# A change to a kernel

A Trainium2 kernel in raw Bass. Each change is traced through the code before it is run; then its result is given, and at the end why.

## The inputs

From the reference program:

~~~python
D_MODEL = 2048
BATCH = 1
SEQ = 256
DEPTH = 2
N_META = 16
CHUNK = 64
Q_BLOCK = 128
NORM_EPS = 1e-6
A_HEADS = 8
A_HEAD_DIM = 128
A_Q_RANK = 512
A_KV_RANK = 256
IDX_HEADS = 16
IDX_DIM = 64
TOPK_MAX = 256
TOPK_FRAC = 4
B_HEADS = 8
B_HEAD_DIM = 128
CONV_K = 4
C_HEADS = 8
C_QK_DIM = 256
C_V_DIM = 512
ROT_BASE = 10000.0
D_FF = -(-8 * D_MODEL // (3 * 256)) * 256
A_WIDTH = A_HEADS * A_HEAD_DIM
B_WIDTH = B_HEADS * B_HEAD_DIM
HY_IN_SIZES = (A_Q_RANK, A_KV_RANK, IDX_DIM, IDX_HEADS, 3 * B_WIDTH, B_WIDTH, B_HEADS, B_HEADS)
HY_IN_COLS = sum(HY_IN_SIZES)
C_QK_WIDTH = C_HEADS * C_QK_DIM
C_V_WIDTH = C_HEADS * C_V_DIM
RET_IN_SIZES = (C_QK_WIDTH, C_QK_WIDTH, C_V_WIDTH, C_V_WIDTH)
RET_IN_COLS = sum(RET_IN_SIZES)
N_EVEN = (DEPTH + 1) // 2
N_ODD = DEPTH // 2
kernel_name = 'hybrid_dsa_gdn_retention_trunk'
_drawn_inputs = setup_inputs
def setup_inputs(seed: int = 0) -> dict:
    key = jax.random.key(seed)
    keys = iter(jax.random.split(key, 32))
    f32 = jnp.float32
    def normal(shape, scale):
        return jax.random.normal(next(keys), shape, f32) * scale
    def gain(shape):
        return 1.0 + normal(shape, 0.02)
    ne, no = N_EVEN, N_ODD
    a_log = jnp.log(jax.random.uniform(next(keys), (ne, B_HEADS), f32, 1.0, 16.0))
    dt = jnp.exp(jax.random.uniform(next(keys), (ne, B_HEADS), f32,
                                    math.log(1e-3), math.log(1e-1)))
    return {
        'x': normal((BATCH, SEQ, D_MODEL), 1.0),
        'meta_tokens': normal((N_META, D_MODEL), 1.0),
        'mix_norm_pre': gain((DEPTH, D_MODEL)),
        'mix_norm_post': gain((DEPTH, D_MODEL)),
        'ffn_norm_pre': gain((DEPTH, D_MODEL)),
        'ffn_norm_post': gain((DEPTH, D_MODEL)),
        'hy_w_in': normal((ne, D_MODEL, HY_IN_COLS), D_MODEL ** -0.5),
        'dsa_q_norm': gain((ne, A_Q_RANK)),
        'dsa_w_uq': normal((ne, A_Q_RANK, A_WIDTH), A_Q_RANK ** -0.5),
        'dsa_w_qidx': normal((ne, A_Q_RANK, IDX_HEADS * IDX_DIM), A_Q_RANK ** -0.5),
        'dsa_kv_norm': gain((ne, A_KV_RANK)),
        'dsa_w_ukv': normal((ne, A_KV_RANK, 2 * A_WIDTH), A_KV_RANK ** -0.5),
        'dsa_kidx_norm': gain((ne, IDX_DIM)),
        'gdn_conv_w': normal((ne, CONV_K, 3 * B_WIDTH), CONV_K ** -0.5),
        'gdn_a_log': a_log,
        'gdn_dt_bias': dt + jnp.log(-jnp.expm1(-dt)),
        'gdn_o_norm': gain((ne, B_HEAD_DIM)),
        'hy_w_out': normal((ne, A_WIDTH + B_WIDTH, D_MODEL), (A_WIDTH + B_WIDTH) ** -0.5),
        'ret_w_in': normal((no, D_MODEL, RET_IN_COLS), D_MODEL ** -0.5),
        'ret_w_out': normal((no, C_V_WIDTH, D_MODEL), C_V_WIDTH ** -0.5),
        'ffn_w_gate': normal((DEPTH, D_MODEL, D_FF), D_MODEL ** -0.5),
        'ffn_w_up': normal((DEPTH, D_MODEL, D_FF), D_MODEL ** -0.5),
        'ffn_w_down': normal((DEPTH, D_FF, D_MODEL), D_FF ** -0.5),
    }
def setup_inputs(seed=0):
    import zlib
    import numpy as np
    out = dict(_drawn_inputs(seed))
    spreads = {}
    factors = {'ffn_norm_post': 2.968, 'dsa_kv_norm': 4.69, 'gdn_o_norm': 8.0}
    for name, (base, spread) in spreads.items():
        noise = np.random.default_rng([zlib.crc32(name.encode()), seed]).standard_normal(out[name].shape)
        drawn = base * np.exp(spread * noise) if base else spread * noise
        out[name] = jnp.asarray(drawn.astype(out[name].dtype))
    for name, factor in factors.items():
        out[name] = (out[name] * factor).astype(out[name].dtype)
    return out
~~~

## The kernel

This version passes the check below. Parts that the changes do not touch are left out, as marked.

~~~python
from contextlib import ExitStack
import numpy as np
import concourse.bass as bass
from concourse import mybir
F32 = mybir.dt.float32
F32R = mybir.dt.float32r
ACT = mybir.ActivationFunctionType
ALU = mybir.AluOpType
AX = mybir.AxisListType
P = 128
D = 2048
META = 16
SEQ = 256
T = META + SEQ
KC = D // P
DFF = 5632
HEADS = 8
EPS = 1e-6
BLK = [(0, 128), (128, 128), (256, 16)]
ROW = [(0, 128), (128, 256), (384, 272)]
ROWS_W = 656
TOPK = 64
IDX_HEADS = 16
IDX_DIM = 64
CH = 91
NCH = 3
LP = CH * NCH
LEVELS = 7
# ... lines 29 to 35 stand in the diff
MASKED = -1.0e30
NONCAUSAL = -3.0e38
TAKEN = -3.4e38
TAKEN_EDGE = -3.3e38
def stage_table():
# ... lines 41 to 97 left out
        self.sem, self.names = sem, names.split()
    def after(self, name, rnd=0):
        return rnd * len(self.names) + (self.names.index(name) + 1)
def trunk(nc, a, out):
    ctx = ExitStack()
    st = stage_table()
    with ctx:
        def sb(name, shape, dt=F32, c=ctx):
            return c.enter_context(nc.sbuf_tensor(name, shape, dt))
        def sem(name):
            return ctx.enter_context(nc.semaphore(name))
# ... lines 109 to 119 left out
        ident = sb("ident", [P, P])
# ... lines 121 to 130 left out
        with ExitStack() as first:
# ... lines 132 to 137 left out
            kidx = sb("kidx", [P, T], F32, first)
            bias = sb("bias", [P, ROWS_W], F32, first)
# ... lines 140 to 159 left out
            state = sb("state", [P, P], F32, first)
            v_new = sb("v_new", [CH, NCH, P], F32, first)
            kd_last = sb("kd_last", [CH, NCH], F32, first)
            top8 = sb("top8", [P, 8], F32, first)
            mx = sb("mx", [P, 3], F32, first)
# ... lines 165 to 172 stand in the diff
            mid_lo = sb("mid_lo", [P, 32 * SEQ], F32R, second)
            ffn_g = sb("ffn_g", [P, 2, T], F32, second)
            ffn_m = sb("ffn_m", [P, 2, T], F32, second)
            rope = sb("rope", [P, 2, T], F32, second)
            lg = sb("lg", [P, HEADS], F32, second)
# ... lines 178 to 183 left out
        def carve(cursor, shape):
            n = int(np.prod(shape[1:]))
            part = flat[0:shape[0], cursor[0]:cursor[0] + n]
            cursor[0] += n
            assert cursor[0] <= KC * T
            return part if len(shape) == 2 else part.rearrange("p (x y) -> p x y", x=shape[1])
        q_some = [gate[:, 0:2 * P], v_h[:, 1:3, :].rearrange("p c t -> p (c t)")]
        q_last = state[:, :]
        c1 = [0]
        lat = carve(c1, [P, 8, T])
        c2 = [0]
        at = carve(c2, [CH, NCH, CH])
        at_l = carve(c2, [CH, NCH, CH])
        qk = carve(c2, [CH, NCH, CH])
        tm = carve(c2, [CH, NCH, CH])
        tt = carve(c2, [CH, NCH, CH])
        ym = carve(c2, [CH, NCH, CH])
        kbg = carve(c2, [CH, NCH, P])
        kd = carve(c2, [CH, NCH, P])
        vb = carve(c2, [CH, NCH, P])
        wneg = carve(c2, [P, LP])
        c3 = list(c2)
        gb8 = carve(list(c2), [HEADS, 2, LP])
        qk_sq = carve(list(c2), [P, 2, T])
        q_h = carve(c3, [P, T])
# ... lines 209 to 214 stand in the diff
        ret_s = carve(c4, [P, REL_W])
        v_rows = carve(c4, [P, 2, 512])
        v_tail = carve(c4, [P, 4, 32])
        v_tail_rows = carve(c4, [P, P])
        v_t = carve(c4, [P, T])
        ret_g = carve(c4, [P, 4, SEQ])
        ps = ctx.enter_context(nc.psum_tensor("ps", [P, 8, 512], F32))
        BK_SUM, BK_D0, BK_D1, BK_0, BK_1, BK_2, BK_3 = 2, 2, 3, 4, 5, 6, 7
# ... lines 223 to 251 left out
                   "scan0 scan1 scan2 two_hi two_lo widx cols01 cols3")
        dots = sem("dots")
        relued = sem("relued")
        scored = sem("scored")
        packed = sem("packed")
# ... lines 257 to 262 stand in the diff
        DV = Steps(sem("dsa_dve"), "scored maxed recips y_lo")
        DA = Steps(sem("dsa_act"), "vt exped probs values turned y_hi")
        GP = Steps(sem("gdn_pe"), "spread scores turned tm0 "
                   + " ".join(f"y{i} z{i} zt{i}" for i in range(1, LEVELS - 1))
                   + f" y{LEVELS - 1} zt{LEVELS - 1} w v0 k0 v1 k1 v2 o2")
        GA = Steps(sem("gdn_act"), "ln rnorm decayed decmat tm0 "
                   + " ".join(f"y{i}" for i in range(1, LEVELS)) + " w vn0 vn1 vn2")
        GV = Steps(sem("gdn_dve"), "select kq kb arg masked mats at0 tt0 rows "
# ... lines 271 to 281 left out
        RA = Steps(sem("ret_act"), "dmask vr0 vr1 k_tail vr2 vr3 g0 g1 osq g2 rooted g3 y_hi")
# ... lines 283 to 302 left out
        def _(sp):
# ... lines 304 to 311 left out
            sp.dma_start(ident[:], a["ident"]).then_inc(const_in, 16)
# ... lines 313 to 318 left out
            def load(slot, width, src, piece):
                sp.wait_ge(lo_ready, 2 * (piece - 1))
                sp.dma_start(raw[:, slot, 0:width], src).then_inc(piece_in[slot], 16)
# ... lines 322 to 369 left out
            for k0, k1 in ((0, 4), (4, 8), (8, 12), (12, 14), (14, 16)):
                sp.wait_ge(h_ready, 3 * KC + k1)
                sp.dma_start(out[:, k0:k1, :], h[:, k0:k1, META:T]).then_inc(out_done, 16)
# ... lines 373 to 378 left out
        def square_slot(norm, k):
            part = [ffn_g, ffn_m][k // 2 % 2] if norm else [sq, conv_acc][k // 2 % 2]
            return part[:, k % 2, FROM[norm]:T]
        @block.tensor
        def _(pe):
# ... lines 384 to 416 left out
            def keep_warm(n):
                for _ in range(n):
                    mm(ps[:, BK_2, 0:P], ones[:], ident[:], True, True)
            def sum_all(norm, t0):
                pe.wait_ge(summed, KC * norm + KC - 2)
                pe.wait_ge(r_ready, norm)
                for b, (c, _) in enumerate(token_blocks(norm)):
                    mm(ps[:, BK_SUM + b, 0:1], sq_sum[:, c:c + P], ones[:, 0:1], True, False)
                pe.wait_ge(squared, KC * norm + KC - 1)
                for b, (c, _) in enumerate(token_blocks(norm)):
# ... lines 427 to 429 left out
                for b, (c, _) in enumerate(token_blocks(norm)):
# ... lines 431 to 434 left out
                for b, (c, n) in enumerate(token_blocks(norm)):
                    last = mm(ps[:, BK_3, c:c + n], r_col[0:n, b:b + 1].to_broadcast([n, P]), ident[0:n, 0:n],
# ... lines 437 to 528 left out
            def part(i, s, k0, k1, ahead=None, quarter=None):
# ... lines 530 to 533 left out
                elif k0 == 0:
                    open_tile(piece + s, tile + s)
                last = multiply(ps[:, s % 2, 0:T], s % 2, k0, k1 - k0, lambda k: x_hi[:, k0 + k],
                                lambda k: x_lo[:, k0 + k], k0 == 0, k1 == KC, piece=piece + s, ahead=ahead)
                if k1 == KC:
                    last.then_inc(products, 1)
            def index_pair(i, slot):
                for c in INDEX_AT.get((i, slot), ()) if isinstance(i, int) else ():
# ... lines 542 to 545 left out
                    bank = BK_D0 + c % 2
                    if c < FOLD0:
                        half = slice(IDX_DIM * (c % 2), IDX_DIM * (c % 2) + IDX_DIM)
                        if c < LAST2:
                            o, q, keys = ps[:, bank, 0:P], q_some[c // 4][half, c // 2 % 2 * P:c // 2 % 2 * P + P], P
                            pe.wait_ge(packed, 4 * (c // 2) + 4)
                        else:
                            o, q, keys = ps[:, bank, 0:T], q_last[half, :], T
                            pe.wait_ge(packed, 16)
                        mm(o, q, kidx[half, 0:keys], True, True).then_inc(dots, 1)
                    elif c == FOLD0:
                        pe.wait_ge(scored, scored_after(LAST2 - 1))
                        last = mm(ps[0:64, bank, 0:P], fold[:, 26:90], v_h[:, 0, :], True, True)
                        last.then_inc(dots, 1)
                    elif c == FOLD2:
                        pe.wait_ge(LV.sem, LV.after("widx"))
                        pe.wait_ge(relued, FOLD0)
                        for q in range(2):
                            last = mm(ps[0:16, bank, 0:T], fold_w[:, q, :], dsa_s[:, q * T:(q + 1) * T], q == 0, q == 1)
                        last.then_inc(dots, 1)
                    else:
                        n_head = c - FULL1
                        half = slice(IDX_DIM * (n_head % 2), IDX_DIM * (n_head % 2) + IDX_DIM)
                        mm(ps[:, bank, 0:2 * P], q_index[half, n_head // 2, P:2 * P], kidx[half, 0:2 * P], True, True
# ... lines 570 to 574 left out
            def dsa_kv(i, bank=BK_D0):
                piece, _, tile, _ = dsa_at(i)
                open_tile(piece + 1, tile + 1)
                multiply(ps[:, 1, 0:T], 1, 0, 2, lambda k: ckv_hi[:, k, 0:T], lambda k: ckv_lo[:, k, 0:T]
                         ).then_inc(products, 1)
                multiply(ps[:, bank, 0:T], 1, 2, 2, lambda k: ckv_hi[:, k, 0:T], lambda k: ckv_lo[:, k, 0:T]
# ... lines 581 to 614 stand in the diff
                pe.wait_ge(DV.sem, DV.after("y_lo", i))
            def c(n):
                return slice(n * CH, (n + 1) * CH)
            def out_sum(i):
                pe.wait_ge(FA.sem, FA.after("o", i))
                mm(ps[:, BK_1, 0:T], ones[:], o_sq, True, True).then_inc(FP.sem, 1)
            def gdn_sums(i):
                pe.wait_ge(gdn_squared, i + 1)
                for w in range(2):
                    if isinstance(i, int) and i == 0:
                        last = mm(ps[:, BK_0 + w, 0:T], ones[:], kq[:, 2 + w, 0:T], True, True)
                    else:
                        last = mm(ps[:, BK_D0 + w, 0:T], ones[:], qk_sq[:, w], True, True)
# ... lines 628 to 632 left out
            def gdn_scores(i):
                pe.wait_ge(GV.sem, GV.after("kb", i))
# ... lines 635 to 639 left out
            def gdn_turn(i):
# ... lines 641 to 643 left out
                for n in range(NCH):
                    nc.tensor.transpose(ps[0:CH, BK_2, n * P:(n + 1) * P], kq[:, 0, c(n)], ident[:])
                for n in range(NCH):
                    last = nc.tensor.transpose(ps[0:CH, BK_3, n * P:(n + 1) * P], qkv[:, 2, c(n)], ident[:])
                last.then_inc(GP.sem, 1)
            def gdn_tm0(i):
                pe.wait_ge(GV.sem, GV.after("tt0", i))
                for n in range(NCH):
                    last = nc.tensor.transpose(ps[0:CH, BK_0, c(n)], tt[:, n], ident[0:CH, 0:CH])
# ... lines 653 to 717 left out
            def mixer_body(i, g, f, d):
# ... lines 719 to 729 left out
                part(i, 0, 0, 4, quarter=d)
                if d is not None:
                    pe.wait_ge(lo_ready, 2 * head_at(i)[0] + 1)
                if first:
                    gdn_sums(g)
                    columns()
                    part(i, 0, 4, 6)
# ... lines 737 to 739 left out
                if not first:
                    part(i, 0, 4, 6)
# ... lines 742 to 744 left out
                part(i, 0, 6, early)
                gdn_scores(g)
                index_pair(i, 2)
                if early < 12:
                    part(i, 0, early, 12)
                gdn_turn(g)
                index_pair(i, 3)
                part(i, 0, 12, 16)
                part(i, 1, 0, 4)
                gdn_tm0(g)
                index_pair(i, 4)
                part(i, 1, 4, 8)
                gdn_y(g, 1)
                part(i, 1, 8, 10)
                gdn_z(g, 1)
                index_pair(i, 5)
                part(i, 1, 10, 11)
                gdn_y(g, 2)
                part(i, 1, 11, 13)
                gdn_z(g, 2)
                index_pair(i, 6)
                part(i, 1, 13, 14)
                gdn_y(g, 3)
                part(i, 1, 14, 16)
                gdn_z(g, 3)
                index_pair(i, 7)
                part(i, 2, 0, 1)
                gdn_y(g, 4)
                part(i, 2, 1, 3)
# ... lines 774 to 777 left out
                part(i, 2, 3, 5, lambda: gdn_y_ready(g, 5))
                gdn_y(g, 5, False)
                part(i, 2, 5, 7, lambda: gdn_z_ready(g, 5))
                gdn_z(g, 5, False)
                index_pair(i, 9)
                part(i, 2, 7, 9, lambda: gdn_y_ready(g, 6))
# ... lines 784 to 786 left out
                part(i, 2, 9, 11, lambda: gdn_z_ready(g, 6))
                gdn_z(g, 6, False)
                index_pair(i, 10)
                part(i, 2, 11, 12)
                gdn_w(g)
                index_pair(i, 11)
                part(i, 2, 12, 14)
                gdn_v(g, 0)
                part(i, 2, 14, 16)
                gdn_o(g, 0)
                index_pair(i, 12)
                part(i, 3, 0, 3)
                gdn_v(g, 1)
                index_pair(i, 13)
                part(i, 3, 3, 6)
                gdn_o(g, 1)
                index_pair(i, 14)
                part(i, 3, 6, 9)
                gdn_v(g, 2)
                index_pair(i, 15)
                part(i, 3, 9, 12)
# ... lines 808 to 815 left out
                part(i, 3, 12, 16)
            part(0, 0, 0, 8)
            pe.wait_ge(LA.sem, LA.after("squared"))
            for k in range(4):
                mm(ps[:, BK_D1, 0:T], ones[:], q_index[:, k], k == 0, k == 3)
# ... lines 821 to 823 left out
            part(0, 0, 8, 16)
            for b in range(2):
                nc.tensor.transpose(ps[:, BK_3, 16 * b:16 * b + 16], lat[0:16, 7, b * P:(b + 1) * P], ident[0:16, 0:16])
            pe.wait_ge(LV.sem, LV.after("pairs"))
            mm(ps[:, BK_3, 32:34], v_h[0:16, 1, :], fold[0:16, 24:26], True, True).then_inc(LP_.sem, 1)
            part(0, 1, 0, 16)
            part(0, 2, 0, 16)
            part(0, 3, 0, 16)
# ... lines 832 to 839 left out
            def columns():
                pe.wait_ge(LV.sem, LV.after("scan2"))
                for w in range(2):
                    for n in range(NCH):
                        c0 = (w * NCH + n) * HEADS
                        last = nc.tensor.transpose(ps[0:CH, BK_2, c0:c0 + HEADS], gb8[:, w, n * CH:(n + 1) * CH],
                                                   ident[0:HEADS, 0:HEADS])
# ... lines 847 to 851 left out
            def mix(n, k0, k1):
                piece, _, tile, _ = LAST_AT[f"mix{n}"]
                if k0 == 0:
                    open_tile(piece, tile)
                last = multiply(ps[:, tile % 2, 0:T], piece % 2, k0, k1 - k0, lambda k: y_hi[:, EARLY_K[k0 + k]],
                                lambda k: y_lo[:, EARLY_K[k0 + k]], k0 == 0, k1 == len(EARLY_K), piece=piece)
# ... lines 858 to 935 left out
            pe.wait_ge(DV.sem, DV.after("y_lo", HEADS - 1))
# ... lines 937 to 975 left out
            def ret_round(i, norm=None):
# ... lines 977 to 991 left out
                for kb, (c0, q0, nq) in enumerate(RROW):
                    k0, nk = BLK[kb]
                    for c in range(2):
                        mm(ps[0:nk, BK_D0, c0:c0 + nq], k_rot[:, c, k0:k0 + nk], q_rot[:, c, q0:q0 + nq],
                           c == 0, c == 1)
                for c in range(2):
                    last = mm(ps[:, BK_D0, 400:416], k_tail[:, c], q_rot[:, c, SEQ - 16:SEQ], c == 0, c == 1)
# ... lines 999 to 1002 left out
                for b in range(2):
                    o = ps[:, BK_0 + b, :].rearrange("p (j t) -> p j t", j=2)
                    for j in range(2):
                        for kb, (c0, q0, nq) in enumerate(RROW):
                            mm(o[:, j, q0:q0 + nq], v_rows[:, kb, (2 * b + j) * P:(2 * b + j + 1) * P],
                               ret_s[:, c0:c0 + nq], j == 0 and kb == 0, False)
# ... lines 1009 to 1025 left out
        def _(act):
            def split_hi(nth, width, piece, signals, step=1, parts=(0, 1)):
                if 0 in parts:
                    act.wait_ge(piece_in[piece % 2], 16 * nth)
                for b, (cut, count) in enumerate(halves(width)):
# ... lines 1031 to 1034 left out
                    nc.scalar.activation(w_hi[:, piece % 2, cut], raw[:, piece % 2, cut],
                                         ACT.Copy).then_inc(hi_ready, count)
# ... lines 1037 to 1047 left out
            def square(norm, k, slot, src, src_ready, ready_at):
# ... lines 1049 to 1054 left out
                nc.scalar.activation(sq[:, slot, t0:T], src[:, ds1(k), t0:T], ACT.Square).then_inc(squared, 1)
            def weigh(norm, k):
                t0 = FROM[norm]
                done = nc.scalar.activation(u[:, ds1(k), t0:T], u[:, ds1(k), t0:T], ACT.Copy,
# ... lines 1059 to 1061 left out
            def take_root(norm, dst):
# ... lines 1063 to 1069 left out
                nc.scalar.activation(dst[:, cut], sums, ACT.Sqrt, scale=1.0 / D, bias=eps_col[:, 0:1]
# ... lines 1071 to 1073 left out
            def fill_x(norm, loaded, after=None):
                t0 = FROM[norm]
                def high(k):
                    nc.scalar.activation(x_hi[:, k, t0:T], h[:, k, t0:T], ACT.Copy, scale=gains[:, norm, k:k + 1]
# ... lines 1078 to 1132 left out
            def split_head(i, s, parts=(0, 1)):
                piece, sig, _, loads = head_at(i)
                w = 4 * P if s == 4 and not (isinstance(i, int) and i < LAG - 1) else FULL
                for p in parts:
# ... lines 1137 to 1145 left out
                    nc.scalar.activation(w_hi[:, s % 2, cut], raw[:, s % 2, cut], ACT.Copy).then_inc(hi_ready, count)
# ... lines 1147 to 1166 left out
            for r, (bank, width) in enumerate(((BK_D1, 4 * P), (BK_0, 2 * P), (BK_1, P))):
                last = nc.scalar.activation(kq[:, 1 + r, 0:T], ps[:, bank, 0:T], ACT.Sqrt, scale=1.0 / width,
                                            bias=eps_col[:, 0:1])
# ... lines 1170 to 1172 left out
            nc.scalar.activation(cq_hi[:], lat[:, 0:4], ACT.Copy).then_inc(LA.sem, 1)
            act.wait_ge(LV.sem, LV.after("norm_kv"))
            nc.scalar.activation(ckv_hi[:, :, 0:T], lat[:, 4:6], ACT.Copy).then_inc(LA.sem, 1)
            split_head(0, 3)
            split_head(0, 4)
            def take_index(t):
                act.wait_ge(products, INDEX_Q[1] + t + 1)
                act.wait_ge(drained, INDEX_Q[2] + t)
                nc.scalar.activation(q_index[:, t], ps[:, t % 2, 0:T], ACT.Copy).then_inc(drained, 1)
# ... lines 1182 to 1193 left out
            nc.scalar.activation(gsel[:, 1, 0:T], gsel[:, 1, 0:T], ACT.Ln, bias=eps_col[0:HEADS, 1:2]).then_inc(LA.sem, 1)
# ... lines 1195 to 1198 left out
            def index_pair(i, slot):
                for c in INDEX_AT.get((i, slot), ()) if isinstance(i, int) else ():
                    bank, at0 = BK_D0 + c % 2, T * (c % 2)
                    act.wait_ge(dots, c + 1)
                    if c == FOLD0:
                        nc.scalar.activation(p_t[0:64, 0:P], ps[0:64, bank, 0:P], ACT.Copy).then_inc(relued, 1)
                    elif c == FOLD2:
                        nc.scalar.activation(p_t[64:80, 0:T], ps[0:16, bank, 0:T], ACT.Copy).then_inc(relued, 1)
                    else:
                        keys = P if c < LAST2 else T if c < FOLD0 else 2 * P
                        if 2 <= c < FOLD0 or c >= FULL1 + 2:
                            act.wait_ge(scored, scored_after(c - 2))
                        nc.scalar.activation(dsa_s[:, at0:at0 + keys], ps[:, bank, 0:keys], ACT.Relu
# ... lines 1212 to 1222 left out
                if f is not None:
                    act.wait_ge(FV.sem, FV.after("om1", f))
                nc.scalar.activation(gate[:], r_post[:], ACT.Silu).then_inc(CA.sem, 1)
            def dsa_vt(i, bank=BK_D0):
                act.wait_ge(products, dsa_at(i)[1] + 3)
# ... lines 1228 to 1253 stand in the diff
                nc.scalar.activation(y_hi[:, ds1(i), :], ps[:, BK_D1, 0:T], ACT.Copy).then_inc(DA.sem, 1)
            def gdn_square(i):
                act.wait_ge(CA.sem, CA.after("silu1", i))
                to = kq[:, 2:4, 0:T] if isinstance(i, int) and i == 0 else qk_sq
                nc.scalar.activation(to, qkv[:, 0:2, 0:T], ACT.Square).then_inc(gdn_squared, 1)
            def gdn_ln(i):
                act.wait_ge(gdn_summed, i + 1)
                bank = BK_0 if isinstance(i, int) and i == 0 else BK_D0
                nc.scalar.activation(kq[:, 2:4, 0:T], ps[:, bank:bank + 2, 0:T], ACT.Ln, bias=eps_col[:, 0:1]
# ... lines 1263 to 1273 left out
            def gdn_tm0(i):
                act.wait_ge(GP.sem, GP.after("tm0", i))
                nc.scalar.activation(tm.rearrange("p n t -> p (n t)"), ps[0:CH, BK_0, 0:LP], ACT.Copy
                                     ).then_inc(GA.sem, 1)
            def gdn_y(i, l):
                act.wait_ge(GP.sem, GP.after(f"y{l}", i))
                if l >= WHOLE:
                    z, m = 1 << l, min(1 << l, CH - (1 << l))
                    nc.scalar.activation(ym[z:z + m, :, 0:z],
                                         ps[0:m, BK_1, 0:NCH * z].rearrange("p (n t) -> p n t", n=NCH), ACT.Copy
                                         ).then_inc(GA.sem, 1)
                    return
                nc.scalar.activation(ym.rearrange("p n t -> p (n t)"), ps[0:CH, BK_1, 0:LP], ACT.Copy
                                     ).then_inc(GA.sem, 1)
            def gdn_w(i):
                act.wait_ge(GP.sem, GP.after("w", i))
                nc.scalar.activation(wneg, ps[:, BK_1, 0:LP], ACT.Copy, scale=-1.0).then_inc(GA.sem, 1)
            def gdn_v(i, n):
                act.wait_ge(GP.sem, GP.after(f"v{n}", i))
                nc.scalar.activation(v_new[:, n], ps[0:CH, BK_3, n * P:(n + 1) * P], ACT.Copy).then_inc(GA.sem, 1)
            def out_take(i):
# ... lines 1295 to 1297 left out
                nc.scalar.activation(o_m, ps[:, BK_0, 0:T], ACT.Copy, scale=lat_gain[:, 7:8])
                nc.scalar.activation(o_sq, ps[:, BK_0, 0:T], ACT.Square).then_inc(FA.sem, 1)
            def out_ln(i):
                act.wait_ge(FP.sem, FP.after("osum", i))
                nc.scalar.activation(o_sq, ps[:, BK_1, 0:T], ACT.Ln, scale=1.0 / P, bias=eps_col[:, 0:1]
# ... lines 1303 to 1306 left out
            def out_y(i):
                act.wait_ge(FV.sem, FV.after("om1", i))
                apart()
                nc.scalar.activation(y_hi[:, ds1(i + HEADS), :], o_m, ACT.Copy).then_inc(FA.sem, 1)
            def mixer_body(i, g, f, d):
# ... lines 1312 to 1317 left out
                if d is not None:
# ... lines 1319 to 1321 left out
                    nc.scalar.activation(w_hi[:, 0, 0:4 * P], raw[:, 0, 0:4 * P], ACT.Copy).then_inc(quarter_hi, 1)
                    nc.scalar.activation(w_hi[:, 0, 4 * P:8 * P], raw[:, 0, 4 * P:8 * P], ACT.Copy
# ... lines 1324 to 1398 left out
            def split_last(name, width, parts=(0, 1), second=0):
                piece = LAST_AT[name][0] + second
                for p in parts:
# ... lines 1402 to 1407 left out
                    nc.scalar.activation(w_hi[:, piece % 2, cut], raw[:, piece % 2, cut], ACT.Copy
# ... lines 1409 to 1495 left out
            def ffn(layer, norm):
                w = T - FROM[norm]
                for half in range(2):
# ... lines 1499 to 1501 left out
                    def mid_hi_of(j, slot):
                        act.wait_ge(mid_ready, HALF * n + j + 1)
                        apart()
                        nc.scalar.activation(mid_hi[:, bass.ds(j * w, w)], ffn_m[:, slot, 0:w], ACT.Copy
# ... lines 1506 to 1527 left out
            def ret_y(i):
                act.wait_ge(RV.sem, RV.after("y", i))
                apart()
                nc.scalar.activation(mid_hi[:, bass.ds(i * 4 * SEQ, 4 * SEQ)],
                                     ret_sq[:].rearrange("p j t -> p (j t)"), ACT.Copy).then_inc(RA.sem, 1)
            def ret_round(i, last):
# ... lines 1534 to 1543 left out
                for s in range(12):
# ... lines 1545 to 1571 left out
                    if s == 11:
                        silu_g(2)
                        act.wait_ge(RP.sem, RP.after("osum", i))
                        nc.scalar.activation(ret_r[:], ps[:, BK_2, 0:SEQ], ACT.Sqrt, scale=1.0 / (4 * P),
                                             bias=eps_col[:, 0:1]).then_inc(RA.sem, 1)
# ... lines 1577 to 1585 left out
        def _(dve):
            V = nc.vector
            def split_lo(slot, width, piece, start=0, end=2):
                for b, (cut, count) in enumerate(halves(width)):
# ... lines 1590 to 1595 left out
            def take_r(norm, dst, meanwhile=None):
# ... lines 1597 to 1599 left out
                V.reciprocal(dst[:, cut], dst[:, cut]).then_inc(r_ready, 1)
# ... lines 1601 to 1643 left out
            def scale(norm, k0, k1):
                t0 = FROM[norm]
                r = ps[:, BK_3, t0:T].unsqueeze(1).to_broadcast([P, k1 - k0, T - t0])
                V.tensor_tensor(u[:, k0:k1, t0:T], u[:, k0:k1, t0:T], r, ALU.mult).then_inc(scaled, k1 - k0)
            def residual(norm, k0, k1):
                t0 = FROM[norm]
                dve.wait_ge(scaled, KC * (norm // 2) + k1)
                V.tensor_tensor(h[:, k0:k1, t0:T], h[:, k0:k1, t0:T], u[:, k0:k1, t0:T], ALU.add
                                ).then_inc(h_ready, k1 - k0)
# ... lines 1653 to 1718 left out
            for r in (0, 32):
                V.tensor_copy(pick[r:r + HEADS, :], ident[r:r + HEADS, r:r + HEADS])
            V.tensor_copy(ones_two[:], ones[0:32 + HEADS, :])
            dve.wait_ge(drained, 8)
            V.tensor_tensor(v_h[0:16, 1, :].rearrange("p (m q) -> p m q", m=8),
# ... lines 1724 to 1726 left out
            V.reciprocal(kq[:, 1:4, 0:T], kq[:, 1:4, 0:T]).then_inc(LV.sem, 1)
# ... lines 1728 to 1734 left out
            V.scalar_tensor_tensor(kidx[:], lat[:, 6], lat_gain[:, 6:7], kq[:, 3, 0:T], ALU.mult, ALU.mult)
# ... lines 1736 to 1760 left out
            V.reciprocal(gb8[:, 1, 0:T], gb8[:, 1, 0:T]).then_inc(LV.sem, 1)
# ... lines 1762 to 1790 left out
            def index_pair(i, slot):
                if not isinstance(i, int):
                    return
                for c in INDEX_AT.get((i, slot), ()):
# ... lines 1795 to 1797 left out
                    keys = P if c < LAST2 else 2 * P
                    one = dsa_s[:, T * (c % 2):T * (c % 2) + keys]
                    acc, w = (v_h[:, 0, :], widx0[:, c:c + 1]) if c < LAST2 else (
                        bias[:, P:3 * P], widx[:, c - FULL1:c - FULL1 + 1])
# ... lines 1802 to 1809 left out
                n, acc = [(80, p_t[0:80, 0:T]), (P, bias[:, P:3 * P])][rnd]
# ... lines 1811 to 1817 left out
                if m == TOPK // 8 - 1:
                    dve.wait_ge(TV.sem, TV.after(f"r{m}", rnd))
                    if rnd == 0:
                        V.tensor_scalar(bias[64:P, 0:P], p_t[0:64, 0:P], TAKEN_EDGE, MASKED, ALU.is_gt, ALU.mult)
                        V.tensor_scalar(bias[0:16, 3 * P:ROWS_W], p_t[64:80, 0:T], TAKEN_EDGE, MASKED, ALU.is_gt,
                                        ALU.mult).then_inc(TV.sem, 1)
                    else:
                        V.tensor_scalar(acc, acc, TAKEN_EDGE, MASKED, ALU.is_gt, ALU.mult).then_inc(TV.sem, 1)
            def dsa_lo(i, s, width, start=0, end=2):
                split_lo(s % 2, width, dsa_at(i)[0] + s, start, end)
            def dsa_take_q(i):
                dve.wait_ge(products, dsa_at(i)[1] + 1)
                V.tensor_copy(q_h, ps[:, 0, 0:T]).then_inc(drained, 1)
            def dsa_take_k(i):
# ... lines 1832 to 1853 stand in the diff
                                ).then_inc(DV.sem, 1)
            def over(ap2, width):
                return ap2.to_broadcast([CH, NCH, width])
            def each(ap2):
                return ap2.unsqueeze(1).to_broadcast([CH, NCH, CH])
# ... lines 1859 to 1893 left out
            def gdn_tt0(i):
# ... lines 1895 to 1897 left out
                V.tensor_tensor(tt, each(ident[0:CH, 0:CH]), at_l, ALU.subtract).then_inc(GV.sem, 1)
# ... lines 1899 to 1933 left out
            def mixer_body(i, g, f, d):
# ... lines 1935 to 2007 left out
                gdn_state(g, 1)
                gdn_select(i)
                split_lo_part(i, 4, range(4))
                index_pair(i, 14)
                index_pair(i, 15)
# ... lines 2013 to 2019 stand in the diff
                piece = LAST_AT[name][0] + second
                split_lo(piece % 2, width, piece, start, end)
            def take_mix(n):
                _, sig, tile, _ = LAST_AT[f"mix{n}"]
                dve.wait_ge(products, sig + 2)
# ... lines 2025 to 2166 left out
            def ret_round(i):
                first = isinstance(i, int) and i == 0
                for s in range(12):
# ... lines 2170 to 2173 left out
                    if s == 11:
                        dve.wait_ge(RA.sem, RA.after("rooted", i))
                        V.reciprocal(ret_r[:], ret_r[:]).then_inc(RV.sem, 1)
# ... lines 2177 to 2198 left out
                    if s == 8:
                        dve.wait_ge(RP.sem, RP.after("scores", i))
                        dve.wait_ge(RA.sem, RA.after("dmask", i))
                        V.scalar_tensor_tensor(ret_s[:, 0:400], ps[:, BK_D0, 0:400], (2 * P) ** -0.5, dmask[:, 0:400],
                                               ALU.mult, ALU.mult).then_inc(RV.sem, 1)
                        V.scalar_tensor_tensor(ret_s[:, 400:REL_W].rearrange("p (j t) -> p j t", j=4),
                                               ps[:, BK_D0, 400:416].unsqueeze(1).to_broadcast([P, 4, 16]),
# ... lines 2206 to 2216 left out
            for k0, k1, k2 in ((0, 4, 8), (4, 8, 12), (8, 12, 14), (12, 14, 16)):
# ... lines 2218 to 2220 left out
                residual(7, k0, k1)
            residual(7, 14, KC)
        @block.gpsimd
        def _(pool):
            G = nc.gpsimd
            G.memset(eps_col[:, 0:1], EPS)
            G.memset(eps_col[:, 1:2], 1.0)
            G.memset(scratch[:], 1.0)
            G.memset(conv_in[:, :, 0:3], 0.0)
            G.memset(qkv[:, :, T:LP], 0.0)
            G.memset(kq[:, 0:2, T:LP], 0.0)
            G.memset(gb8[:, :, T:LP], 0.0)
            G.memset(conv_acc[:, 2, 0:P], 0.0)
            G.memset(gb_two[:].bitcast(F32), 0.0)
            G.memset(pick[:], 0.0)
            G.memset(p_t[0:64, P:T], NONCAUSAL)
            G.memset(bias[0:64, 0:P], 0.0)
            G.memset(gsel[:, :, T:LP], 0.0).then_inc(cleared, 1)
            for t in range(8):
                pool.wait_ge(drained, INDEX_Q[2] + t + 1)
                G.tensor_copy(q_some[t // 4][:, 64 * (t % 4):64 * (t % 4) + 64], q_index[:, t, 64:P]).then_inc(packed, 1)
                G.tensor_copy(q_last[:, 16 * t:16 * t + 16], q_index[:, t, 2 * P:T]).then_inc(packed, 1)
            def hide_folded():
                pool.wait_ge(relued, FOLD2 + 1)
                G.affine_select(out=p_t[0:64, 0:P], in_=p_t[0:64, 0:P], pattern=[[-1, P]], compare_op=ALU.is_ge,
                                fill=NONCAUSAL, base=64, channel_multiplier=1).then_inc(causal, 1)
                pool.wait_ge(causal, 1)
                G.affine_select(out=p_t[0:80, 0:T], in_=p_t[0:80, 0:T], pattern=[[-1, T]], compare_op=ALU.is_ge,
                                fill=NONCAUSAL, base=2 * P - 64, channel_multiplier=1).then_inc(causal, 1)
            def hide_later(b):
                q0, n = BLK[b]
                acc = bias[0:n, ROW[b][0]:ROW[b][0] + ROW[b][1]]
                pool.wait_ge(scored, scored_after(N_DOTS - 1))
                G.affine_select(out=acc, in_=acc, pattern=[[-1, ROW[b][1]]], compare_op=ALU.is_ge, fill=NONCAUSAL,
                                base=q0, channel_multiplier=1).then_inc(causal, 1)
            def finish_bias(b):
                q0, n = BLK[b]
                acc = bias[0:n, ROW[b][0]:ROW[b][0] + ROW[b][1]]
                pool.wait_ge(TV.sem, TV.after("chosen", b % 2))
                G.affine_select(out=acc, in_=acc, pattern=[[-1, ROW[b][1]]], compare_op=ALU.is_ge, fill=MASKED,
                                base=q0, channel_multiplier=1).then_inc(bias_done, 1)
            def level(i, l):
# ... lines 2263 to 2266 left out
                G.tensor_tensor(at_l, at, levels[:, l].unsqueeze(1).to_broadcast([CH, NCH, CH]), ALU.mult
# ... lines 2268 to 2271 left out
                level(0, l)
            finish_bias(0)
            finish_bias(2)
            for l in range(1, WHOLE):
                if l == 2:
# ... lines 2277 to 2282 stand in the diff
            def square_sum(norm):
                t0 = FROM[norm]
                def add(k, slot):
                    pool.wait_ge(squared, KC * norm + k + 1)
                    if isinstance(k, int) and k == 0:
                        G.tensor_copy(sq_sum[:, t0:T], sq[:, slot, t0:T]).then_inc(summed, 1)
                    else:
                        pool.wait_ge(summed, KC * norm + k)
                        G.tensor_tensor(sq_sum[:, t0:T], sq_sum[:, t0:T], sq[:, slot, t0:T], ALU.add
# ... lines 2292 to 2302 left out
            with pool.Fori(0, HEADS) as i:
                for s, (dst, t0) in enumerate(((q_rot, META), (k_rot, 0))):
                    pool.wait_ge(drained, tile0 + 12 * i + 2 * s + 2)
                    G.tensor_tensor(dst[:, 0], rot_a[:, 0, t0:T], dst[:, 0], ALU.subtract)
                    G.tensor_tensor(dst[:, 1], rot_a[:, 1, t0:T], dst[:, 1], ALU.add).then_inc(RG.sem, 1)
                pool.wait_ge(RA.sem, RA.after("osq", i))
                G.tensor_tensor(ret_sq[:, 0:2], ret_sq[:, 0:2], ret_sq[:, 2:4], ALU.add).then_inc(RG.sem, 1)
                pool.wait_ge(RG.sem, RG.after("pair", i))
                G.tensor_tensor(ret_sq[:, 0], ret_sq[:, 0], ret_sq[:, 1], ALU.add).then_inc(RG.sem, 1)
# ... lines 2312 to 2318 left out
def kernel(**inputs):
# ... lines 2320 to 2362 left out
    arrays["ident"] = np.eye(P, dtype=np.float32)
# ... lines 2364 to 2376 left out
    for (c0, q0, nq), (k0, nk) in zip(RROW, BLK):
        dist = (META + q0 + np.arange(nq))[None, :] - (k0 + np.arange(nk))[:, None]
        rel[:nk, c0:c0 + nq] = np.where(dist >= 0, dist, 1.0e9)
# ... lines 2380 to 2392 left out
~~~

## The check

Each version is built for the chip and then run in the instruction-level simulator with its race detector on. The run must end, and the outputs must be finite and agree with the reference within bounds. A version can fail by a data race, a semaphore race, a deadlock, NaN or inf, wrong values, a read of memory that it has not written, or a refusal by the build. The simulator fills memory that was never written with NaN and refuses most reads of bytes that still belong to an earlier tile. The race detector takes semaphore waits and drains, with what follows from them, as order. Queue order serves between TensorE's matmuls and transposes, except in the row-tile case below; on another engine it does not order a compute instruction's write after an earlier compute instruction's read, whatever the distance. It also counts as data races, when nothing orders them, two engines on one PSUM bank and 32-partition quadrant, reads included; two matmuls from different row tiles of one tiling mode into one bank and quadrant; and two Pool instructions in which different Q7 cores both read or both write the same 16 partitions, the cores being counted from each operand's start partition. A wait on an engine's compute instruction covers its earlier compute instructions. Most reads of SBUF or PSUM bytes last written under another tensor's name are refused, padding included.

## Change 1, to the kernel above

~~~diff
--- before.py
+++ after.py
@@ -29,7 +29,9 @@
 WHOLE = 5
 HALF = DFF // P // 2
 SUB = HALF // 2
-TROW = [(0, 0, 272), (272, 128, 144), (416, 256, 16)]
+QB = [(0, 91), (91, 91), (182, 90)]
+QROW = [(0, 91), (91, 182), (273, 272)]
+KROW = [(0, 0, 272), (272, 91, 181), (453, 182, 90)]
 RROW = [(0, 0, 256), (256, 112, 144)]
 R_TAIL = T - 32
 REL_W = 400 + 4 * 16
@@ -165,8 +167,8 @@
             rs = sb("rs", [P, 3], F32, first)
             rinv = sb("rinv", [P, 3], F32, first)
             v_h = sb("v_h", [P, 3, P], F32, first)
-            dsa_s = sb("dsa_s", [P, ROWS_W], F32, first)
-            p_t = sb("p_t", [P, 432], F32, first)
+            dsa_s = sb("dsa_s", [P, 546], F32, first)
+            p_t = sb("p_t", [P, 543], F32, first)
             gsel = dsa_s[0:HEADS, 0:2 * LP].rearrange("p (w t) -> p w t", w=2)
         with ExitStack() as second:
             mid_hi = sb("mid_hi", [P, 32 * SEQ], F32R, second)
@@ -209,6 +211,7 @@
         k_h = carve(c3, [P, T])
         o_sq = carve(c3, [P, T])
         o_m = carve(c3, [P, T])
+        bias_q = [bias[0:91, 0:91], carve(c3, [91, 182]), kidx[0:90, :]]
         c4 = [0]
         rel = carve(c4, [P, REL_W])
         dmask = carve(c4, [P, REL_W])
@@ -257,6 +260,8 @@
         TV = Steps(sem("top_dve"), " ".join(f"m{i} r{i}" for i in range(TOPK // 8)) + " chosen")
         causal = sem("causal")
         bias_done = sem("bias_done")
+        bias_clear = sem("bias_clear")
+        bias_moved = sem("bias_moved")
         CV = Steps(sem("conv_dve"), "t00 t01 t02 t03 t10 t11 t12 t13 t20 t21 t22 t23")
         CA = Steps(sem("conv_act"), "silu0 silu1 silu2 gate")
         DP = Steps(sem("dsa_pe"), "logits vturned turned attended")
@@ -581,34 +586,36 @@
                          ).then_inc(products, 1)
             def dsa_vturn(i):
                 pe.wait_ge(DA.sem, DA.after("probs", i))
-                for b, (q0, n) in enumerate(BLK):
-                    last = nc.tensor.transpose(ps[0:n, BK_D1, b * P:(b + 1) * P], p_t[:, q0:q0 + n], ident[:])
-                last.then_inc(DP.sem, 1)
+                for b, (q0, n) in enumerate(QB):
+                    nc.tensor.transpose(ps[0:n, BK_D1, b * P:(b + 1) * P], p_t[:, q0:q0 + n], ident[:])
+                c0 = QROW[2][0] + q0
+                nc.tensor.transpose(ps[0:n, BK_D1, 3 * P:3 * P + n], dsa_s[0:n, c0:c0 + n], ident[0:n, 0:n]
+                                    ).then_inc(DP.sem, 1)
             def dsa_logits(i, g=None):
                 if g is not None:
                     pe.wait_ge(GA.sem, GA.after("ln", g))
                 pe.wait_ge(drained, dsa_at(i)[2] + 2)
                 pe.wait_ge(DA.sem, DA.after("vt", i))
-                for b, (q0, n) in enumerate(BLK):
-                    keys = ROW[b][1]
-                    o = ps[0:n, BK_D0, 128 * b:128 * b + keys] if b < 2 else ps[0:n, BK_D1, 0:keys]
+                for b, (q0, n) in enumerate(QB):
+                    c0, keys = QROW[b]
+                    o = ps[0:n, BK_D0, c0:c0 + keys] if b < 2 else ps[0:n, BK_D1, 0:keys]
                     last = mm(o, q_h[:, q0:q0 + n], k_h[:, 0:keys], True, True)
                 last.then_inc(DP.sem, 1)
             def dsa_turn(i):
                 dsa_vturn(i)
-                for kb, (c0, qf, nq) in enumerate(TROW):
-                    k0, nk = BLK[kb]
-                    for b, (q0, n) in enumerate(BLK):
+                for kb, (c0, qf, nq) in enumerate(KROW[:2]):
+                    k0, nk = QB[kb]
+                    for b, (q0, n) in enumerate(QB):
                         if b >= kb:
                             c = c0 + q0 - qf
                             last = nc.tensor.transpose(ps[0:nk, BK_D0, c:c + n],
-                                                       dsa_s[0:n, ROW[b][0] + k0:ROW[b][0] + k0 + nk],
+                                                       dsa_s[0:n, QROW[b][0] + k0:QROW[b][0] + k0 + nk],
                                                        ident[0:n, 0:n])
                 last.then_inc(DP.sem, 1)
             def dsa_attend(i):
                 pe.wait_ge(DA.sem, DA.after("turned", i))
-                for kb, (c0, qf, nq) in enumerate(TROW):
-                    nk = BLK[kb][1]
+                for kb, (c0, qf, nq) in enumerate(KROW):
+                    nk = QB[kb][1]
                     last = mm(ps[:, BK_D1, qf:qf + nq], v_h[0:nk, kb, :], p_t[0:nk, c0:c0 + nq], kb == 0, kb == 2)
                 last.then_inc(DP.sem, 1)
             def dsa_end(i):
@@ -1228,26 +1235,27 @@
                 nc.scalar.activation(p_t[:, 0:T], ps[:, bank, 0:T], ACT.Copy).then_inc(DA.sem, 1)
             def dsa_values(i):
                 act.wait_ge(DP.sem, DP.after("vturned", i))
-                nc.scalar.activation(v_h[:, 0:2].rearrange("p b t -> p (b t)"), ps[:, BK_D1, 0:2 * P], ACT.Copy)
-                nc.scalar.activation(v_h[0:16, 2], ps[0:16, BK_D1, 2 * P:3 * P], ACT.Copy).then_inc(DA.sem, 1)
+                nc.scalar.activation(v_h[0:91, 0:2].rearrange("p b t -> p (b t)"), ps[0:91, BK_D1, 0:2 * P], ACT.Copy)
+                nc.scalar.activation(v_h[0:90, 2], ps[0:90, BK_D1, 2 * P:3 * P], ACT.Copy).then_inc(DA.sem, 1)
             def dsa_exp(i):
                 act.wait_ge(DV.sem, DV.after("maxed", i))
-                for b, (q0, n) in enumerate(BLK):
-                    c0, keys = ROW[b]
+                for b, (q0, n) in enumerate(QB):
+                    c0, keys = QROW[b]
                     last = nc.scalar.activation(dsa_s[0:n, c0:c0 + keys], dsa_s[0:n, c0:c0 + keys], ACT.Exp,
                                                 bias=mx[0:n, b:b + 1], accum_out=rs[0:n, b:b + 1])
                 last.then_inc(DA.sem, 1)
             def dsa_probs(i):
                 act.wait_ge(DV.sem, DV.after("recips", i))
-                for b, (q0, n) in enumerate(BLK):
-                    c0, keys = ROW[b]
+                for b, (q0, n) in enumerate(QB):
+                    c0, keys = QROW[b]
                     last = nc.scalar.activation(dsa_s[0:n, c0:c0 + keys], dsa_s[0:n, c0:c0 + keys], ACT.Copy,
                                                 scale=rinv[0:n, b:b + 1])
                 last.then_inc(DA.sem, 1)
             def dsa_turned(i):
                 act.wait_ge(DP.sem, DP.after("turned", i))
-                nc.scalar.activation(p_t[:, 0:416], ps[:, BK_D0, 0:416], ACT.Copy)
-                nc.scalar.activation(p_t[0:16, 416:432], ps[0:16, BK_D0, 416:432], ACT.Copy).then_inc(DA.sem, 1)
+                nc.scalar.activation(p_t[0:91, 0:453], ps[0:91, BK_D0, 0:453], ACT.Copy)
+                nc.scalar.activation(p_t[0:90, 453:543], ps[0:90, BK_D1, 3 * P:3 * P + 90], ACT.Copy
+                                     ).then_inc(DA.sem, 1)
             def dsa_y(i):
                 act.wait_ge(DP.sem, DP.after("attended", i))
                 apart()
@@ -1832,22 +1840,23 @@
                 dve.wait_ge(products, dsa_at(i)[1] + 2)
                 V.tensor_copy(k_h, ps[:, 1, 0:T]).then_inc(drained, 1)
             def dsa_score(i):
+                dve.wait_ge(bias_moved, 4 * 16)
                 dve.wait_ge(DP.sem, DP.after("logits", i))
-                for b, (q0, n) in enumerate(BLK):
-                    c0, keys = ROW[b]
-                    src = ps[0:n, BK_D0, 128 * b:128 * b + keys] if b < 2 else ps[0:n, BK_D1, 0:keys]
-                    last = V.scalar_tensor_tensor(dsa_s[0:n, c0:c0 + keys], src, P ** -0.5, bias[0:n, c0:c0 + keys],
+                for b, (q0, n) in enumerate(QB):
+                    c0, keys = QROW[b]
+                    src = ps[0:n, BK_D0, c0:c0 + keys] if b < 2 else ps[0:n, BK_D1, 0:keys]
+                    last = V.scalar_tensor_tensor(dsa_s[0:n, c0:c0 + keys], src, P ** -0.5, bias_q[b],
                                                   ALU.mult, ALU.add)
                 last.then_inc(DV.sem, 1)
                 dve.wait_ge(DV.sem, DV.after("scored", i))
-                for b, (q0, n) in enumerate(BLK):
-                    c0, keys = ROW[b]
+                for b, (q0, n) in enumerate(QB):
+                    c0, keys = QROW[b]
                     last = V.tensor_reduce(mx[0:n, b:b + 1], dsa_s[0:n, c0:c0 + keys], AX.X, ALU.max, negate=True)
                 last.then_inc(DV.sem, 1)
             def dsa_recip(i):
                 dve.wait_ge(DA.sem, DA.after("exped", i))
-                V.reciprocal(rinv[:, 0:2], rs[:, 0:2])
-                V.reciprocal(rinv[0:16, 2:3], rs[0:16, 2:3]).then_inc(DV.sem, 1)
+                V.reciprocal(rinv[0:91, 0:2], rs[0:91, 0:2])
+                V.reciprocal(rinv[0:90, 2:3], rs[0:90, 2:3]).then_inc(DV.sem, 1)
             def dsa_y(i):
                 dve.wait_ge(DA.sem, DA.after("y_hi", i))
                 V.tensor_tensor(y_lo[:, ds1(i), :], ps[:, BK_D1, 0:T], y_hi[:, ds1(i), :], ALU.subtract
@@ -2013,7 +2022,6 @@
                 take_tile(i, 3)
             mixer_body(1, 0, None, None)
             mixer_body(2, 1, 0, None)
-            dve.wait_ge(bias_done, 3)
             with dve.Fori(0, HEADS - LAG) as i:
                 mixer_body(i + 3, i + 2, i + 1, i)
             def last_lo(name, width, start=0, end=2, second=0):
@@ -2277,6 +2285,15 @@
                     hide_later(1)
                 level(1, l)
             finish_bias(1)
+            G.memset(bias_q[1][:, P:182], MASKED).then_inc(bias_clear, 1)
+            G.memset(bias_q[2][:, 2 * P:T], MASKED).then_inc(bias_clear, 1)
+            pool.wait_ge(bias_done, 3)
+            pool.wait_ge(bias_clear, 2)
+            for to, part in ((bias_q[1][0:37, 0:P], bias[91:P, 0:P]),
+                             (bias_q[1][37:91, :], bias[0:54, P:P + 182]),
+                             (bias_q[2][0:74, 0:2 * P], bias[54:P, P:3 * P]),
+                             (bias_q[2][74:90, :], bias[0:16, 3 * P:ROWS_W])):
+                pool.dma_start(to, part).then_inc(bias_moved, 16)
             with pool.Fori(2, HEADS) as i:
                 for l in range(1, WHOLE):
                     level(i, l)
~~~

### Trace

1. Hunks in order.
 - Constants: `TROW` goes; `QB`, `QROW` and `KROW` cut the 272 tokens into 91/91/90.
 - SBUF: `dsa_s` goes from 656 to 546 columns, `p_t` from 432 to 543.
 - `bias_q`: a view of `bias`, a new carve `[91, 182]` from `c3`, and a view of `kidx`.
 - Semaphores `bias_clear` and `bias_moved` are added.
 - PE: vturn gains a fourth transpose into BK_D1 at 384; logits, turn and attend take the new blocks.
 - ACT: values, exp, probs and turned take the new shapes.
 - DVE: the score waits on `bias_moved` and reads `bias_q`; recip takes new shapes; the wait `bias_done, 3` before the loop goes.
 - Pool: two memsets, two waits, four DMAs.

2. Sizes. `QROW` ends at 273+272 = 545 ≤ 546. `KROW` ends at 453+90 = 543, exactly `p_t`. Other users of `dsa_s`: `gsel` needs 2·273 = 546; the index work reaches 272+272 = 544. Net growth is one fp32 column per partition, so no space sum is due. The carve: `c2` holds 6·273 + 3·384 + 273 = 3063; `c3` adds 4·272 to reach 4151; plus 182 gives 4333 ≤ 4352, so the assert holds.

3. Does the new carve overlap something live? Columns 4151..4332 lie above `lat` (2176), `qk_sq` (3063+544 = 3607), `gb8` (3609) and `o_m` (ends 4151). The `c4` buffers end at 3·464+1024+128+128+272+1024 = 3968. Whatever else the left-out lines store through the tensor under `flat` is not printed. In the printed code it is disjoint from everything live.

4. Bias placement, row by row.
 - `bias_q[0]`: queries 0..90, keys 0..90, direct.
 - `bias[91:P, 0:P]`, 37 rows, goes to local rows 0..36: queries 91..127, keys 0..127.
 - `bias[0:54, P:P + 182]` goes to local rows 37..90: queries 128..181, keys 0..181.
 - `bias[54:P, P:3 * P]`, 74 rows, goes to local 0..73: queries 182..255, keys 0..255.
 - `bias[0:16, 3 * P:ROWS_W]`, 272 columns, goes to local 74..89: queries 256..271.
 
 The unfilled corners are queries 91..127 against keys 128..181, and queries 182..255 against keys 256..271. Both are wholly non-causal, and the memsets give them MASKED. Every byte the score reads is written.

5. Order inside Pool. Memset `[:, P:182]` overlaps the second DMA in rows 37..90; memset `[:, 2 * P:T]` overlaps the fourth. `pool.wait_ge(bias_clear, 2)` stands before all four DMAs. The sources come from `finish_bias`, three increments, and `pool.wait_ge(bias_done, 3)` covers them. The DMAs write disjoint areas, so they need no order among themselves. Both memsets start at partition 0 and write different bytes.

6. Does the memset of `kidx` race with PE's index matmuls? `finish_bias(1)` first waits `TV.after("chosen", 1)`. Round 1 works on `bias[:, P:3 * P]`, whose `hide_later` waits `scored_after(N_DOTS - 1)`. Each score follows `relued`, which follows `dots`. PE completes matmuls in order, so every `kidx` read is complete before Pool's memset. The DVE write of `kidx` is older still.

7. `bias_moved`: four DMAs of 16 make 64, and `dve.wait_ge(bias_moved, 4 * 16)` is the full total. The Trainium skill warns that DMAs sharing a semaphore can fill intermediate counts, but only the total is waited for here. The value never falls, so the wait repeats safely each trip. It also covers `bias_q[0]`, since the DMAs were issued after `bias_done` reached 3.

8. The removed wait. `mixer_body(0..2)` pass `d = None`, so the first score falls in the loop at d = 0, where the new wait stands. Pool reaches its DMAs after `chosen` of round 1, which DVE produces through its own index work. Pool's other new waits are on its own increments. No cycle is seen in the printed lines.

9. Logits. b = 0 writes BK_D0 0:91, b = 1 91:273, b = 2 BK_D1 0:272. `dsa_score` reads the same ranges through `c0`. Operand shapes are [91,91], [91,182], [90,272] against the same in `bias_q`. One input is PSUM, the other SBUF, both from partition 0: legal.

10. Vturn. V blocks go to BK_D1 0:128, 128:256 and 256:384, on 91, 91 and 90 partitions. After the loop `q0, n` = 182, 90, so `c0` = 455 and `dsa_s[0:90, 455:545]` lands at 384:474, inside 512. Are the probabilities ready? The function begins with `DA.after("probs", i)`, so yes. DVE's read of BK_D1 is earlier on the chain scored, maxed, exped, recips, probs. The increment sits on the fourth transpose, so ACT cannot open BK_D1 while PE still writes it.

11. Turn. kb = 0: targets 0, 91, 182; sources 0:91, 91:182, 273:364. kb = 1: targets 272 and 363; sources 182:273 and 364:455. BK_D0 is filled 0:453 on 91 partitions, just what ACT's first copy reads. Its second reads BK_D1 384:474 on 90. Could attend overwrite that? `dsa_attend` waits `turned`, raised by this second copy. The ACT read of BK_D1 in `dsa_values` runs beside PE writes to BK_D0, a different bank.

12. Does another PE user of BK_D1 come between turn and attend? `gdn_sums` uses it, but logits waits `GA.after("ln", g)`, so the call for `g` is earlier than the logits. `index_pair` returns nothing for the loop register. Some calls stand in left-out lines, the tail's `dsa_kv` bank among them, so this is closed for printed lines only.

13. Attend. `p_t[0:91, 0:272]`, `p_t[0:91, 272:453]` and `p_t[0:90, 453:543]` meet `v_h` rows 91, 91, 90, all written by values. Outputs are 0:272, 91:272, 182:272; the first clears the bits, the others add on the columns it set. `rs`, `mx` and `rinv` are read only on rows written: 91 for columns 0:2, 90 for column 2.

14. Weighing. No fault was found. The riskiest new access is the carve and `kidx` as long-lived bias stores, read by every head's score. `dve.wait_ge(bias_moved, 4 * 16)` closes their writing, and the `chosen` wait closes the older `kidx` reads. What remains is an unprinted reuse of those bytes in the tail, which would show as a race or wrong values. The forecast is that it passes.

Verdict before the run: it passes the check (chance of passing: 80 in 100).

### Result

The version passed the check. It also gave the right result on a Trainium2 chip.

## Why change 1 passed

A near version failed with a data race:

~~~text
PsumBankConflict: PSUM bank conflict (core 0): Activation READ(ps) and the earlier PE WRITE(ps) both use PSUM bank 3, partitions 0-31, and nothing orders them: the earlier instruction is PE instruction #1509 and engine Activation is only synchronized with PE instructions through #1503.
Prior Instruction I-2442 :  PE Matmult out=[dt.float32@ps_set+1920:[[4096, 90], [1, 90]]] in=[dt.float32@ident_set:[[128, 90], [1, 90]], dt.float32@dsa_s_set+455:[[546, 90], [1, 90]]] start_tensor_calc=True stop_tensor_calc=True is_transpose=True tile_size=(128, 128) tile_position=(0, 0)  update:S[dsa_pe]++1
[cut]
~~~

From that version to this one:

~~~diff
--- before.py
+++ after.py
@@ -588,6 +588,8 @@
                 pe.wait_ge(DA.sem, DA.after("probs", i))
                 for b, (q0, n) in enumerate(QB):
-                    last = nc.tensor.transpose(ps[0:n, BK_D1, b * P:(b + 1) * P], p_t[:, q0:q0 + n], ident[:])
-                last.then_inc(DP.sem, 1)
+                    nc.tensor.transpose(ps[0:n, BK_D1, b * P:(b + 1) * P], p_t[:, q0:q0 + n], ident[:])
+                c0 = QROW[2][0] + q0
+                nc.tensor.transpose(ps[0:n, BK_D1, 3 * P:3 * P + n], dsa_s[0:n, c0:c0 + n], ident[0:n, 0:n]
+                                    ).then_inc(DP.sem, 1)
             def dsa_logits(i, g=None):
                 if g is not None:
@@ -602,11 +604,11 @@
             def dsa_turn(i):
                 dsa_vturn(i)
-                for kb, (c0, qf, nq) in enumerate(KROW):
+                for kb, (c0, qf, nq) in enumerate(KROW[:2]):
                     k0, nk = QB[kb]
                     for b, (q0, n) in enumerate(QB):
                         if b >= kb:
                             c = c0 + q0 - qf
-                            o = ps[0:nk, BK_D0, c:c + n] if kb < 2 else ps[0:nk, BK_D1, 3 * P:3 * P + n]
-                            last = nc.tensor.transpose(o, dsa_s[0:n, QROW[b][0] + k0:QROW[b][0] + k0 + nk],
+                            last = nc.tensor.transpose(ps[0:nk, BK_D0, c:c + n],
+                                                       dsa_s[0:n, QROW[b][0] + k0:QROW[b][0] + k0 + nk],
                                                        ident[0:n, 0:n])
                 last.then_inc(DP.sem, 1)
~~~

The tightest place is PSUM bank 3, `BK_D1`. `dsa_values` copies the turned values out of it while PE is already running the rest of `dsa_turn`. In this version all four transposes into that bank stand in `dsa_vturn`, and `.then_inc(DP.sem, 1)` sits on the last one, at `3 * P:3 * P + n`. ACT's wait for `vturned` therefore covers every one of them. The loop `enumerate(KROW[:2])` then writes only `BK_D0`, bank 2, beside ACT's read.

The near version raised `vturned` after three transposes and made the fourth as the sixth transpose of `dsa_turn`, in the `kb == 2` arm. The message fits by count: ACT is synchronized through #1503, five `BK_D0` transposes follow, and #1509 writes `ps_set+1920` (3·512 + 384) from `dsa_s_set+455`. The ACT instruction is cut off; likely it is a copy of `dsa_values`.

The deciding rule is the stated check, and the PSUM page agrees: two engines on one bank and 32-partition quadrant collide even at disjoint columns. That page says the chip raises an error; the near version on a chip is not run.

The block's later reader, `dsa_turned`, waits `turned`, and `dsa_attend` waits that copy.

The trace in hindsight. The forecast was right. Steps 10 and 11 decided it: "The increment sits on the fourth transpose", and ACT's read then "runs beside PE writes to BK_D0, a different bank". Step 14 ranks the bias stores as riskiest, whereas the near failure was in bank 3.

Step 8 is false in "`mixer_body(0..2)` pass `d = None`": the printed calls with `None` there are two, `mixer_body(1, 0, None, None)` and `mixer_body(2, 1, 0, None)`.

Steps 3 and 12 left tail uses in unprinted lines open; step 6 leans on the unprinted `scored_after`. The pass settles for the simulator that none of these breaks the check. The right result on the chip is a separate run.

To carry over. When a PSUM block is moved into a bank that another engine reads midway, check that the semaphore wait opening that read covers every write to that bank and quadrant that does not itself wait for the read, not merely the last write of the columns read.
